# A change to a kernel

A Trainium2 kernel in Tile. Each change is traced through the code before it is run; then its result is given, and at the end why.

## The inputs

From the reference program:

~~~python
D_MODEL = 1024
BATCH = 1
SEQ = 256
DEPTH = 1
MEM_LEN = 256
HEAD_DIM = 64
N_HEADS = D_MODEL // HEAD_DIM
N_KV_GROUPS = 4
HEADS_PER_GROUP = N_HEADS // N_KV_GROUPS
CMP_BLOCK = 32
CMP_STRIDE = 16
SEL_BLOCK = 64
SEL_TOP_N = 16
WINDOW = 512
Q_BLOCK = 128
SEL_Q_CHUNK = 16
CONV_CH = D_MODEL
CONV_WIDTH = 31
X_HEADS = 4
X_HEAD_DIM = D_MODEL // X_HEADS
D_FF = int(math.ceil(8 * D_MODEL / 3 / 256)) * 256
REL_BUCKETS = 32
REL_MAX_DIST = 128
EPS = 1e-6
SPLIT_SIZES = (
    2 * CONV_CH,
    N_HEADS * HEAD_DIM,
    N_KV_GROUPS * HEAD_DIM,
    N_KV_GROUPS * HEAD_DIM,
    N_KV_GROUPS * HEAD_DIM,
    N_KV_GROUPS * HEAD_DIM,
    N_KV_GROUPS * HEAD_DIM,
    N_KV_GROUPS * HEAD_DIM,
    3 * N_HEADS,
    D_MODEL,
    D_MODEL,
)
N_IN = sum(SPLIT_SIZES)
SPLIT_POINTS = tuple(int(v) for v in np.cumsum(SPLIT_SIZES)[:-1])
kernel_name = "hybrid_conformer_nsa_block"
_drawn_inputs = setup_inputs
def setup_inputs(seed: int = 0) -> dict:
    key = jax.random.key(seed)
    ks = jax.random.split(key, 24)
    f32 = jnp.float32
    def nrm(k, shape, scale):
        return jax.random.normal(k, shape, f32) * scale
    def gain(k, shape):
        return 1.0 + 0.02 * jax.random.normal(k, shape, f32)
    return {
        "x": jax.random.normal(ks[0], (BATCH, SEQ, D_MODEL), f32),
        "mem": jax.random.normal(ks[1], (BATCH, MEM_LEN, D_MODEL), f32),
        "norm_mix_g": gain(ks[2], (DEPTH, D_MODEL)),
        "w_in": nrm(ks[3], (DEPTH, D_MODEL, N_IN), D_MODEL ** -0.5),
        "conv_dw_w": nrm(ks[4], (DEPTH, CONV_WIDTH, CONV_CH), CONV_WIDTH ** -0.5),
        "conv_dw_b": nrm(ks[5], (DEPTH, CONV_CH), 0.02),
        "conv_ln_g": gain(ks[6], (DEPTH, CONV_CH)),
        "conv_ln_b": nrm(ks[7], (DEPTH, CONV_CH), 0.02),
        "conv_pw_w": nrm(ks[8], (DEPTH, CONV_CH, D_MODEL), CONV_CH ** -0.5),
        "cmp_pos": nrm(ks[9], (DEPTH, 2, CMP_BLOCK, HEAD_DIM), 0.1),
        "cmp_w1": nrm(ks[10], (DEPTH, 2, CMP_BLOCK, HEAD_DIM, HEAD_DIM), (CMP_BLOCK * HEAD_DIM) ** -0.5),
        "cmp_w2": nrm(ks[11], (DEPTH, 2, HEAD_DIM, HEAD_DIM), HEAD_DIM ** -0.5),
        "w_out": nrm(ks[12], (DEPTH, D_MODEL, D_MODEL), D_MODEL ** -0.5),
        "norm_x_g": gain(ks[13], (DEPTH, D_MODEL)),
        "xq_w": nrm(ks[14], (DEPTH, D_MODEL, X_HEADS * X_HEAD_DIM), D_MODEL ** -0.5),
        "xkv_w": nrm(ks[15], (DEPTH, D_MODEL, 2 * X_HEADS * X_HEAD_DIM), D_MODEL ** -0.5),
        "xo_w": nrm(ks[16], (DEPTH, X_HEADS * X_HEAD_DIM, D_MODEL), (X_HEADS * X_HEAD_DIM) ** -0.5),
        "norm_ffn_g": gain(ks[17], (DEPTH, D_MODEL)),
        "ffn_in_w": nrm(ks[18], (DEPTH, D_MODEL, 2 * D_FF), D_MODEL ** -0.5),
        "ffn_out_w": nrm(ks[19], (DEPTH, D_FF, D_MODEL), D_FF ** -0.5),
        "rel_bias": nrm(ks[20], (REL_BUCKETS, N_HEADS), 0.5),
        "final_norm_g": gain(ks[21], (D_MODEL,)),
    }
def setup_inputs(seed=0):
    import zlib
    import numpy as np
    out = dict(_drawn_inputs(seed))
    spreads = {}
    factors = {'norm_mix_g': 6.244,
     'conv_dw_b': 11.177,
     'conv_ln_g': 20.724,
     'conv_ln_b': 21.775,
     'cmp_pos': 3.526,
     'norm_x_g': 142.515,
     'norm_ffn_g': 11.169,
     'final_norm_g': 20.835}
    for name, (base, spread) in spreads.items():
        noise = np.random.default_rng([zlib.crc32(name.encode()), seed]).standard_normal(out[name].shape)
        drawn = base * np.exp(spread * noise) if base else spread * noise
        out[name] = __import__('jax').numpy.asarray(drawn.astype(out[name].dtype))
    for name, factor in factors.items():
        out[name] = (out[name] * factor).astype(out[name].dtype)
    return out
~~~

## The kernel

This version passes the check below. Parts that the changes do not touch are left out, as marked.

~~~python
import math
from contextlib import ExitStack
from itertools import chain, islice
import concourse.bass as bass
import concourse.tile as tile
from concourse import mybir
from concourse._compat import with_exitstack
F32 = mybir.dt.float32
F32R = mybir.dt.float32r
AF = mybir.ActivationFunctionType
ALU = mybir.AluOpType
AX = mybir.AxisListType
P = 128
D = 1024
S = 256
NB = D // P
HEADS = 16
GROUPS = 4
HD = 64
TAPS = 31
PAD = TAPS - 1
D_FF = 2816
NF = D_FF // P
BUCKETS = 32
MAX_DIST = 128
EPS = 1e-6
BIG = 1e30
NCMP = 15
MIX = 6
ON_G = 16
FIRST, PERIODS, AFTER, LEFT = 6, (6, 7, 5, 5, 6, 5, 4, 2), 2, 2
WARM = 10
FAST, STEPS = 7, (7, 0, 1, 2, 8, 3, 4, 5, 6)
CHUNKS = (
    [f"k{j}" for j in range(4)] + [f"u{j}" for j in range(8)]
    + ["kc", "vc"] + [f"q{j}" for j in range(4)] + ["ks", "kw", "vs", "vw"]
    + [f"ga{j}" for j in range(4)] + [f"gc{j}" for j in range(4)]
    + [f"pw{j}" for j in range(4)] + [f"wo{j}" for j in range(4)]
# ... lines 39 to 41 left out
CHUNK_AT = {n: i for i, n in enumerate(CHUNKS)}
POOLED = CHUNKS[CHUNK_AT["u3"]:CHUNK_AT["gc0"]]
PP_GMIX, PP_GX, PP_GF, PP_GO, PP_LG, PP_LB, PP_DB = (NB * i for i in range(7))
PP_DW = 7 * NB
PP_POS = PP_DW + NB * TAPS
PP_SOP = PP_POS + 32
PP_W2K = PP_SOP + 32
PP_W2V = PP_W2K + P
PP_END = PP_W2V + HD
CP_ID, CP_CM, CP_HM = 0, P, P + 2
CP_GS = CP_HM + 8
CP_END = CP_GS + 3 * HEADS
def _buckets():
# ... lines 55 to 57 left out
    for n in range(S):
        if n < half:
            res.append(n)
            continue
        b = half
        while b < BUCKETS - 1 and n ** half >= half ** half * ratio ** (b + 1 - half):
            b += 1
        res.append(b)
    return res
def _groups():
    far = [S - 1 - (16 * n + 31) for n in range(16)]
    rows = [(_buckets()[d] + 1 if d >= 0 else 0) + 1 for d in far]
    groups, n = [], 0
    while n < 16:
        m = n
        while m < 16 and sum(rows[n:m + 1]) <= P:
            m += 1
        groups.append(list(range(n, m)))
        n = m
    return rows, groups
CROWS, CGROUPS = _groups()
RT_CB = 512
RT_END = RT_CB + 16 * HEADS
# ... lines 81 to 96 left out
):
    nc = tc.nc
    PSUM = bass.MemoryType.PSUM
    sb = ctx.enter_context(tc.tile_pool(name="sb", bufs=1))
    mmp = ctx.enter_context(tc.tile_pool(name="mmp", bufs=2, space=PSUM))
    axp = ctx.enter_context(tc.tile_pool(name="axp", bufs=1, space=PSUM))
    drp = ctx.enter_context(tc.tile_pool(name="drp", bufs=1, space=bass.MemoryType.DRAM))
    def long(name, slot, shape=(P, NB, S), dt=F32):
        return sb.tile(list(shape), dt, tag=f"L{slot}", name=name)
    def longs(names, slots, dt=F32R):
        return [long(n, i, dt=dt) for n, i in zip(names, slots)]
    def twin(name, dt=F32R, at=0):
        t = sb.tile([P, 2 * NB * S + 128], dt, tag="LL", name=name)[:, at:at + 2 * NB * S].rearrange("p (c k s) -> p c k s", c=2, k=NB)
        return t, t[:, 0], t[:, 1]
    def small(name, shape, dt=F32, tag=None, bufs=1):
        return sb.tile(shape, dt, tag=tag or name, name=name, bufs=bufs)
    def bank(name):
        four.append(0)
        if "s" in four[0] and len(four) % 2:
            return axp.tile([P, 2, S], F32, tag="s", name=name, bufs=2)
        return mmp.tile([P, 2, S], F32, tag="mm", name=name)
    four = ["s"]
    def aux(name, shape, tag, bufs):
        return axp.tile(shape, F32, tag=tag, name=name, bufs=bufs)
    def f(ap):
        return ap.bitcast(F32)
# ... lines 123 to 130 left out
    def roots(at):
        return nc.scalar.activation(table[:, at:at + 1], eps_t[:, 0:1], AF.Sqrt)
    ident = cpt[:, CP_ID:CP_ID + P]
    eps1, eps256 = eps_t[:, 0:1], eps_t[:, 1:2]
    def col(base, j):
        return ppt[:, base + j:base + j + 1]
# ... lines 137 to 155 left out
    def set_apart(name, tag, low=None):
        pair = []
        def hi():
            pair.append(sb.tile([P, 1024 + 64 if low else 2 * 1024 + 112], F32R, tag=tag, name=f"{name}h"))
            return pair[0][:, 0:1024 + 64]
        def lo():
            if low:
                return sb.tile([P, 1024 + 112], F32R, tag=low, name=f"{name}l")[:, 112:]
            return pair[0][:, 1024 + 112:]
        apart[name], aparts[name] = hi, lo
# ... lines 166 to 171 left out
    def behind(*marks):
        stack = ExitStack()
        for m in marks:
            stack.enter_context(tc.issue_after(m.ins))
        return stack
    loads, held = {}, {}
    def ahead(name, slot, pieces=(4, 4)):
        w = held[name] = long(f"{name}w", slot, (P, NB, 256))
        at = 0
        for n in pieces:
            nc.sync.dma_start(w[:, at:at + n], wst[CHUNK_AT[name]][:, at:at + n])
            at += n
    def raw(name, i):
        if name in held:
            return held[name][:, 4 * i:4 * i + 4]
        w = small(f"{name}_{i}", [P, 4, 256], tag="w", bufs=4)
        loads[f"{name}_{i}"] = nc.sync.dma_start(w, wst[CHUNK_AT[name]][:, 4 * i:4 * i + 4])
        return w
    def halved(name, i):
        return split(raw(name, i), [P, 4, 256], f"{name}_{i}")
    def half(src, name):
        if name in held:
            w = held[name]
        else:
            w = small(name, list(src.shape), tag="w", bufs=4)
        nc.sync.dma_start(w, src)
        return split(w, list(src.shape), name)
    def product(o, wh, wl, xh, xl, start, stop):
        nc.tensor.matmul(o, lhsT=wh, rhs=xh, start=start, stop=False)
        nc.tensor.matmul(o, lhsT=wh, rhs=xl, start=False, stop=False)
        nc.tensor.matmul(o, lhsT=wl, rhs=xh, start=False, stop=stop)
    last = []
    def in_line():
        return behind(*last)
    def rows(ps, w, x, i, nat=False, line=True):
        for row, (wi, xi) in enumerate(((0, 0), (0, 1), (1, 0))):
            for b in range(2):
                cs = slice(b * P, b * P + P)
                for k in range(4):
                    kb = 4 * i + k
                    lhsT, rhs = (x[xi][:, kb, cs], w[wi][:, k]) if nat else (w[wi][:, k, cs], x[xi][:, kb])
                    with in_line() if line else ExitStack():
                        mm = nc.tensor.matmul(ps[:, b], lhsT=lhsT, rhs=rhs, start=row + b + kb == 0, stop=kb == NB - 1 and row == 2 and b == 1)
            if line:
                last[:] = [mm]
            yield
    def sweep(*args, **kw):
        for _ in rows(*args, **kw):
            pass
    in_order = CHUNKS[CHUNK_AT["kc"]:CHUNK_AT["pw0"]]
    def gemm(name, x, nat=False):
        ps = bank(f"ps_{name}")
        for i in range(2):
            sweep(ps, halved(name, i), x, i, nat, name in in_order)
        return ps
    def gemm_nat(name, x):
        return gemm(name, x, True)
    def whole(name, x):
        ps = bank(f"ps_{name}")
        for i in range(2):
            w = raw(name, i)
            for k in range(4):
                kb = 4 * i + k
                for b in range(2):
                    cs = slice(b * P, b * P + P)
                    mm = nc.tensor.matmul(ps[:, b], lhsT=w[:, k, cs], rhs=x[:, kb], start=kb + b == 0, stop=kb == NB - 1 and b == 1)
        last[:] = [mm]
        return ps
    def by_halves(names, x):
        pss = [mmp.tile([P, 2, S], F32, tag="mm", name=f"ps_{n}") if j < 2 else aux(f"ps_{n}", [P, 2, S], "s", 2)
               for j, n in enumerate(names)]
        for i in range(2):
            for n, ps in zip(names, pss):
                sweep(ps, halved(n, i), x, i, line=False)
                if i:
                    yield n, ps
    def part(hi, lo, src):
        copy = nc.scalar.activation(hi, src, AF.Copy)
        low = nc.vector.tensor_tensor(out=lo, in0=src, in1=f(hi), op=ALU.subtract)
        return copy, low
    def folded(a, eng):
        n = a.shape[1]
        while n > 1:
            n //= 2
            eng.tensor_tensor(out=a[:, 0:n], in0=a[:, 0:n], in1=a[:, n:2 * n], op=ALU.add)
        return a[:, 0]
    def newton(v, name):
        I32 = mybir.dt.int32
        g, t = (small(f"{c}_{name}", [P, 2]) for c in ("nr", "nt"))
        nc.vector.tensor_scalar(out=t.bitcast(I32), in0=v.bitcast(I32), scalar1=1, scalar2=None, op0=ALU.arith_shift_right)
        nc.vector.tensor_scalar(out=g.bitcast(I32), in0=t.bitcast(I32), scalar1=-1.0, scalar2=float(0x5F3759DF), op0=ALU.mult,
                                op1=ALU.add)
        for _ in range(4):
            nc.gpsimd.tensor_tensor(out=t, in0=g, in1=g, op=ALU.mult)
            nc.gpsimd.tensor_tensor(out=t, in0=t, in1=v, op=ALU.mult)
            nc.gpsimd.tensor_scalar(out=t, in0=t, scalar1=-0.5, scalar2=1.5, op0=ALU.mult, op1=ALU.add)
            nc.gpsimd.tensor_tensor(out=g, in0=g, in1=t, op=ALU.mult)
        return g
    def rnorm(sq, name, scale=1.0, tag="o"):
        ps = aux(f"rn_{name}", [P, 2, 2], tag, 1)
        sqs = sq if isinstance(sq, list) else [sq]
        for i, sq in enumerate(sqs):
# ... lines 274 to 283 left out
    def spread(r, name, tag="o"):
        ps = aux(f"sp_{name}", [P, S], tag, 1)
        for tb in range(2):
            nc.tensor.matmul(ps[:, tb * P:tb * P + P], lhsT=r[:, tb:tb + 1].to_broadcast([P, P]), rhs=ident,
                             start=True, stop=True)
        return ps
    warm = aux("warm", [P, P], "o", 1)
    for _ in range(WARM):
        nc.tensor.matmul(warm, lhsT=ones, rhs=ones, start=True, stop=True)
    memh, meml, hh, hl, kxh, kxl = longs(("memh", "meml", "hh", "hl", "kxh", "kxl"), range(6))
    mem, h = (memh, meml), (hh, hl)
# ... lines 295 to 297 left out
    for at in range(0, NB, 2):
# ... lines 299 to 310 left out
    def kx(j):
        ps = gemm(f"k{j}", mem) if j else whole("k0", mem_t)
        with behind(*first["x3"] if j > 1 else ()):
            part(kxh[:, 2 * j:2 * j + 2], kxl[:, 2 * j:2 * j + 2], ps[:])
    kx(0)
    for i in range(2):
        hs = slice(4 * i, 4 * i + 4)
        part(memh[:, hs], meml[:, hs], mem_t[:, hs])
    kx(1)
    for i in range(2):
        hs = slice(4 * i, 4 * i + 4)
        nc.scalar.activation(sq[:, hs], xt_t[:, hs], AF.Square)
    for n in (4, 2):
# ... lines 324 to 326 left out
    for i in range(4):
        hs = slice(2 * i, 2 * i + 2)
        for kb in (2 * i, 2 * i + 1):
            vec = nc.vector.scalar_tensor_tensor(out=hf[:, kb], in0=xt_t[:, kb], scalar=col(PP_GMIX, kb),
# ... lines 331 to 343 left out
    def product_of(j, t, to):
        for i in range(2):
            nc.scalar.activation(to[:, i], vt[j + i][:, t:t + S], AF.Identity, scale=col(PP_DW + TAPS * (j + i), t),
                                 bias=col(PP_DB, j + i) if t == 0 else 0.0)
    def taps_v(j, ts, out):
        acc = aux(f"yp{j}", [P, 2, S], "pt", 2)
        product_of(j, ts[0], acc)
        for n, t in enumerate(ts[1:]):
# ... lines 352 to 375 left out
    def joined(j, other):
        nc.gpsimd.tensor_tensor(out=yt[:, j:j + 2], in0=yt[:, j:j + 2], in1=other, op=ALU.add)
        yield
    part67 = small("part67", [P, 2, S], tag="pr", bufs=4)
    taps = range(TAPS)
    def by_turns(a, b, alone):
        yield from islice(a, alone)
        for _ in a:
            yield
            yield next(b, None)
        yield from b
# ... lines 387 to 389 left out
    def convolve(n_v, n_g, *marks):
        here = tc.cur_priority
        tc.cur_priority = here + 1500
        with behind(*marks):
            for _ in range(n_v):
                next(on_v, None)
            for _ in range(n_g):
                next(on_g, None)
        tc.cur_priority = here
# ... lines 399 to 407 left out
    with behind(loads["u6_1"]):
        nc.sync.dma_start(relt, rel)
        nc.sync.dma_start(cbt, cb)
    rel_ps = aux("rel_ps", [P, 384], "s", 2)
    nc.tensor.matmul(rel_ps, lhsT=relt[:, 0:P], rhs=relt[:, P:512],
                     start=True, stop=True)
    nsc = small("nsc", [P, 2, HEADS, 16])
    cb_ps = aux("cb_ps", [P, 2, 16, HEADS], "s", 2)
    for qb in range(2):
        for i, ns in enumerate(CGROUPS):
            n0, n1 = ns[0], ns[-1] + 1
            nc.tensor.matmul(cb_ps[:, qb, n0:n1].rearrange("p n h -> p (n h)"), lhsT=cbt[:, i, qb * P:qb * P + P],
                             rhs=relt[:, RT_CB + 16 * n0:RT_CB + 16 * n1], start=True, stop=True)
    nc.scalar.activation(nsc, cb_ps.rearrange("p q n h -> p q h n"), AF.Copy)
    rel_sb = small("rel_sb", [HEADS, 384], tag="pr", bufs=4)
    nc.scalar.activation(rel_sb, rel_ps[:HEADS], AF.Copy)
    line = drp.tile([HEADS, 8, 384], F32, name="line")
    nc.sync.dma_start(line, rel_sb.unsqueeze(1).to_broadcast([HEADS, 8, 384]))
    row = line[:]
    def bias_of(hp):
        t = small(f"nb{hp}", [P, 2, S], tag="nb", bufs=2)
        for k in range(2):
            nc.sync.dma_start(t[:, k], bass.AP(tensor=row.tensor, offset=row.offset + 8 * 384 * (2 * hp + k) + P - 1,
                                               ap=[[384 - 16, 8], [-1, 16], [1, S]]))
        return t
# ... lines 433 to 456 left out
    def hidden():
        z_ps = aux("z_ps", [P, 64], "o", 1)
        for l in range(16):
            for kv in range(2):
# ... lines 461 to 469 left out
    def compressed():
        kc_ps = aux("kc_ps", [P, GROUPS, 16], "s0", 1)
        nc.tensor.matmul(kc_ps, lhsT=ppt[:, PP_W2K:PP_W2K + P], rhs=zz[:, 0, :64].rearrange("p (g n) -> p g n", g=GROUPS),
                         start=True, stop=True)
        part(kcp[:, :, 0], kcp[:, :, 1], kc_ps[:])
        vc_ps = aux("vc_ps", [P, 2, HD], "o", 1)
        for i in range(2):
            nc.tensor.matmul(vc_ps[:, i], lhsT=zz[:, 1, i * P:i * P + P], rhs=ppt[:, PP_W2V:PP_W2V + HD],
                             start=True, stop=True)
        nc.scalar.activation(vcs, vc_ps, AF.Copy)
    qt = twin("qt")[1:]
    for j in range(4):
# ... lines 482 to 485 left out
            act = nc.scalar.activation(q1[b][64:128], ps[64:128, b], AF.Copy, scale=-0.125)
        for b in range(2):
            nc.vector.scalar_tensor_tensor(out=q0[b][64:128], in0=ps[0:64, b], scalar=-0.125, in1=f(q0[b][0:64]),
                                           op0=ALU.mult, op1=ALU.subtract)
            vec = nc.vector.scalar_tensor_tensor(out=q1[b][0:64], in0=ps[64:128, b], scalar=-0.125, in1=f(q1[b][64:128]),
                                                 op0=ALU.mult, op1=ALU.subtract)
        convolve(8, 2, act, vec)
        with behind(*last):
            if j == 0:
                hidden()
            elif j == 2:
                compressed()
    kdh, kdl = (long(n, i, (P, GROUPS, 2, S), F32R) for n, i in (("kdh", 10), ("kdl", 14)))
    for br, name in enumerate(("ks", "kw")):
        ps = gemm(name, h)
        for lo, g in ((0, 0), (64, 1)):
            for to in (lo, 64 - lo):
                act = nc.scalar.activation(kdh[to:to + 64, g::2, br], ps[lo:lo + 64], AF.Copy)
        for lo, g in ((0, 0), (64, 1)):
            for to in (lo, 64 - lo):
                vec = nc.vector.tensor_tensor(out=kdl[to:to + 64, g::2, br], in0=ps[lo:lo + 64],
                                              in1=f(kdh[lo:lo + 64, g::2, br]), op=ALU.subtract)
        convolve(6, 1, act, vec)
    for br, name in enumerate(("vs", "vw")):
        ps = gemm_nat(name, h)
        act = nc.scalar.activation(vst[:, :, br], ps, AF.Copy)
        convolve(10, 1, act, splits[name + "_1"][1])
    ng = 3 * HEADS
    wg = small("wg", [P, NB, 64])
    nc.sync.dma_start(wg, wgn)
    g_ps = aux("g_ps", [P, S], "s0", 1)
    for kb in range(NB):
        nc.tensor.matmul(g_ps[64 * (kb % 2):64 * (kb % 2) + 64], lhsT=wg[:, kb], rhs=hf[:, kb], start=kb < 2, stop=kb >= NB - 2)
    sgn = small("sgn", [P, S], tag="sg", bufs=3)
    igd = small("igd", [P, HEADS, 2, 2])
    igc = small("igc", [P, 2, HEADS])
    convolve(8 * TAPS, TAPS, nc.scalar.activation(sgn, g_ps, AF.Copy))
    sga, sgc = longs(("sga", "sgc"), (11, 13), F32)
    ysum = small("ysum", [P, 2, S], tag="vw", bufs=4)
    def layer_norm_sum():
        nc.gpsimd.tensor_tensor(out=ysum, in0=yt[:, 0:2], in1=yt[:, 2:4], op=ALU.add)
        for j in (6, 4):
            nc.gpsimd.tensor_tensor(out=ysum, in0=ysum, in1=yt[:, j:j + 2], op=ALU.add)
        return folded(ysum, nc.gpsimd)
    def layer_norm_squares(total):
        mu = aux("mu", [P, S], "o", 1)
        nc.tensor.matmul(mu, lhsT=ones, rhs=total, start=True, stop=True)
        ssum = small("ssum", [P, 2, S], tag="vw", bufs=4)
        for j in range(0, NB, 2):
            js = slice(j, j + 2)
            nc.vector.tensor_tensor(out=yt[:, js], in0=yt[:, js], in1=mu.unsqueeze(1).to_broadcast([P, 2, S]),
                                    op=ALU.subtract)
            if j == 0:
                nc.scalar.activation(ssum, yt[:, js], AF.Square)
            else:
                sq2 = small(f"sq2_{j}", [P, 2, S], tag="vt", bufs=4)
                nc.scalar.activation(sq2, yt[:, js], AF.Square)
                nc.vector.tensor_tensor(out=ssum, in0=ssum, in1=sq2, op=ALU.add)
        return folded(ssum, nc.vector)
    def layer_norm_scale(r):
        rl = small("rl", [P, S], tag="sg", bufs=3)
        nc.scalar.activation(rl, spread(r, "l"), AF.Copy)
        for j in range(0, NB, 2):
            js = slice(j, j + 2)
            nc.vector.tensor_tensor(out=yt[:, js], in0=yt[:, js], in1=rl.unsqueeze(1).to_broadcast([P, 2, S]), op=ALU.mult)
    def gate(j, few=iter(())):
        ps = bank(f"ps_ga{j}")
        for i in range(2):
            for _ in rows(ps, halved(f"ga{j}", i), h, i):
                for _ in range(3):
                    next(few, None)
        return nc.scalar.activation(sga[:, 2 * j:2 * j + 2], ps, AF.Copy if j == 3 else AF.Sigmoid)
    sums = small("sums", [P, HEADS, 2, 2])
    sumc = small("sumc", [P, 2, HEADS])
    mins = small("mins", [P, HEADS, 2, 2])
    def qh(hd, qb):
        return qt[hd // 8][:, hd % 8, qb * P:qb * P + P]
    def compressed_scores():
        for qb in range(2):
            cs_ps = aux(f"cs_ps{qb}", [P, HEADS, 2, 16], "s", 2)
            for hd in range(HEADS):
                with in_line():
                    last[:] = [nc.tensor.matmul(cs_ps[:, hd], lhsT=qh(hd, qb), rhs=kcp[:, hd // 4], start=True, stop=True)]
                yield
            for i in range(2):
                nc.vector.tensor_tensor(out=nsc[:, qb], in0=cs_ps[:, :, i], in1=nsc[:, qb], op=ALU.add)
    few = compressed_scores()
    four[0] = ""
    gate(0, few)
    gate(1, few)
    for _ in few:
        pass
    gt_ps = aux("gt_ps", [P, 2, ng], "o", 1)
    for tb in range(2):
        nc.tensor.matmul(gt_ps[:, tb], lhsT=sgn[:, tb * P:tb * P + P], rhs=cpt[:, CP_GS:CP_GS + ng], start=tb == 0, stop=tb == 1)
    sgt = small("sgt", [P, 2, ng], tag="sg", bufs=3)
    nc.scalar.activation(sgt, gt_ps, AF.Sigmoid)
    nc.vector.reciprocal(igc, sgt[:, :, 0:HEADS])
    vec = nc.vector.reciprocal(igd.rearrange("p h t b -> p t b h"),
                               sgt[:, :, HEADS:3 * HEADS].rearrange("p t (b h) -> p t b h", b=2))
    hm = cpt[:, CP_HM:CP_HM + 8].unsqueeze(2).to_broadcast([P, 8, HD])
    with behind(vec):
        for i in range(2):
            nc.vector.tensor_tensor(out=vcm[:, 8 * i:8 * i + 8], in0=vcs[:, i].unsqueeze(1).to_broadcast([P, 8, HD]), in1=hm,
                                    op=ALU.mult)
    mark = gate(2)
    def compressed_weights(*marks):
        mc = small("mc", [P, 2, HEADS])
        with behind(*marks, mins_of[1]):
            nc.vector.tensor_reduce(out=mc, in_=nsc, axis=AX.X, op=ALU.min)
            nc.vector.tensor_tensor(out=nsc, in0=nsc, in1=mc.unsqueeze(3).to_broadcast([P, 2, HEADS, 16]), op=ALU.subtract)
            with behind(copies[0]):
                nc.scalar.activation(nsc, nsc, AF.Exp, scale=-1.0)
            nc.vector.tensor_reduce(out=sumc, in_=nsc, axis=AX.X, op=ALU.add)
            nc.vector.scalar_tensor_tensor(out=sumc, in0=sumc, scalar=1e-30, in1=igc, op0=ALU.max, op1=ALU.mult)
            nc.vector.reciprocal(sumc, sumc)
            nc.vector.tensor_tensor(out=sumc, in0=sumc, in1=cpt[:, CP_CM:CP_CM + 2].unsqueeze(2).to_broadcast([P, 2, HEADS]), op=ALU.mult)
            nc.vector.tensor_tensor(out=nsc, in0=nsc, in1=sumc.unsqueeze(3).to_broadcast([P, 2, HEADS, 16]), op=ALU.mult)
    def heads_of(hp):
        return 2 * hp, 2 * hp + 1
    def scores(hp):
        g = hp // 2
        nbp = bias_of(hp)
        s0 = aux(f"s0_{hp}", [P, 2, 2, P], "s0", 1)
        p0 = small(f"p0_{hp}", [P, 2, 2, P], tag="p0", bufs=2)
        s1s, p1 = [], []
        def later_half(hd):
            s1 = aux(f"s1_{hd}", [P, 2, S], "s", 2)
            with in_line():
                for i, t in enumerate((kdh, kdl)):
                    mm = nc.tensor.matmul(s1, lhsT=qh(hd, 1), rhs=t[:, g].rearrange("p b t -> p (b t)"), start=i == 0, stop=i == 1)
            last[:] = [mm]
            s1s.append(s1)
        later_half(2 * hp)
        for k, hd in enumerate(heads_of(hp)):
            with in_line():
                for i, t in enumerate((kdh, kdl)):
                    mm = nc.tensor.matmul(s0[:, k], lhsT=qh(hd, 0), rhs=t[:, g, :, 0:P], start=i == 0, stop=i == 1)
        last[:] = [mm]
        later_half(2 * hp + 1)
        for k, hd in enumerate(heads_of(hp)):
            for br in range(2):
                red = nc.vector.tensor_tensor_reduce(out=p0[:, k, br], in0=s0[:, k, br], in1=nbp[:, k, P:S], scale=1.0, scalar=3e38,
                                                     op0=ALU.add, op1=ALU.min, accum_out=mins[:, hd, 0, br:br + 1])
        for k, hd in enumerate(heads_of(hp)):
            p1.append(small(f"p1_{hd}", [P, 2, S], tag="pr", bufs=4))
            for br in range(2):
                with behind(red):
                    low = nc.vector.tensor_tensor_reduce(out=p1[k][:, br], in0=s1s[k][:, br], in1=nbp[:, k], scale=1.0, scalar=3e38,
                                                   op0=ALU.add, op1=ALU.min, accum_out=mins[:, hd, 1, br:br + 1])
        mins_of.append(low)
        if hp == 1:
            first["gc2_1"] = red,
        return p0, p1
    def weights(hp, p0, p1, *late):
        exp = []
        for qb in range(2):
            for k, hd in enumerate(heads_of(hp)):
                for br in range(2):
                    t = p1[k][:, br] if qb else p0[:, k, br]
                    with behind(*late) if qb else ExitStack():
                        exp.append(nc.scalar.activation(t, t, AF.Exp, scale=-1.0, bias=mins[:, hd, qb, br:br + 1],
                                                        accum_out=sums[:, hd, qb, br:br + 1]))
        sc = sums[:, 2 * hp:2 * hp + 2].rearrange("p h t b -> p (h t b)")
        nc.vector.scalar_tensor_tensor(out=sc, in0=sc, scalar=1e-30, in1=igd[:, 2 * hp:2 * hp + 2].rearrange("p h t b -> p (h t b)"),
                                       op0=ALU.max, op1=ALU.mult)
        nc.vector.reciprocal(sc, sc)
        for k, hd in enumerate(heads_of(hp)):
            for br in range(2):
                nc.vector.tensor_scalar(out=p1[k][:, br], in0=p1[k][:, br], scalar1=sums[:, hd, 1, br:br + 1],
                                        scalar2=None, op0=ALU.mult)
                norm = nc.vector.tensor_scalar(out=p0[:, k, br], in0=p0[:, k, br], scalar1=sums[:, hd, 0, br:br + 1],
                                               scalar2=None, op0=ALU.mult)
        return exp[-1], norm
    copies = []
    def turned(name, srcs):
        ps = aux(f"pt_{name}", [P, 4, P], *(("pt", 2) if name[0] == "a" else ("s0", 1)))
        with in_line():
            for i, src in enumerate(srcs):
                mm = nc.tensor.transpose(ps[:, i], src, ident)
        last[:] = [mm]
        t = small(f"ptt_{name}", [P, 4, P], tag="vt" if name[0] == "a" else "vw", bufs=4)
        copies.append(nc.scalar.activation(t, ps, AF.Copy))
        return t
    def output(g, turns):
        o_ps = aux(f"o_{g}", [P, 2, S], "o", 1)
        gs = slice(g * HD, g * HD + HD)
        with in_line():
            for i in range(2):
                hp = 2 * g + i
                mm = nc.tensor.matmul(o_ps[:, i], lhsT=vcm[:, 2 * hp:2 * hp + 2].rearrange("p h d -> p (h d)"),
                                      rhs=pct[:, hp // 4], start=i == 0, stop=False)
        last[:] = [mm]
        for i, (ta, tb) in enumerate(turns):
            for br in range(2):
                with in_line():
                    for k in range(2):
                        mm = nc.tensor.matmul(o_ps[HD * k:HD * k + HD, i, P:S], lhsT=vst[:, 1, br, gs], rhs=tb[:, 2 * k + br],
                                              start=False, stop=False)
                last[:] = [mm]
                with in_line():
                    for k in range(2):
                        mm = nc.tensor.matmul(o_ps[HD * k:HD * k + HD, i], lhsT=vst[:, 0, br, gs],
                                              rhs=ta[k][:, 2 * br:2 * br + 2].rearrange("p t q -> p (t q)"),
                                              start=False, stop=i + br == 2)
                last[:] = [mm]
        if g < 3:
            gated(g, o_ps)
        return o_ps
    def gated(g, o_ps):
        gs = slice(2 * g, 2 * g + 2)
        nc.vector.tensor_tensor(out=sga[:, gs], in0=o_ps, in1=sga[:, gs], op=ALU.mult)
    mins_of = []
    p = [scores(0)]
    late = gate(3)
    with behind(mark):
        exp = weights(0, *p[0], late)
    vxh, vxl = (long(n, i, (P, 2, D), F32R) for n, i in (("vxh", 2), ("vxl", 3)))
    def between():
        for name in [f"gc{j}" for j in range(4)] + [f"v{j}" for j in range(4)]:
            j, gc = int(name[-1]), name[0] == "g"
            ps = bank(f"ps_{name}")
            for i in range(2):
                for n, _ in enumerate(rows(ps, halved(name, i), h if gc else mem, i, not gc)):
                    if i and n == 2:
                        if gc:
                            nc.scalar.activation(sgc[:, 2 * j:2 * j + 2], ps, AF.Copy)
                        else:
                            part(vxh[:, :, 256 * j:256 * j + 256], vxl[:, :, 256 * j:256 * j + 256], ps[:])
                    yield
    work = between()
    def rest(n):
        for _ in range(n):
            next(work)
    total = layer_norm_sum()
    rest(FIRST)
    pct = small("pct", [P, 2, S], tag="vw", bufs=4)
    turns = []
    for hp, n in enumerate(PERIODS):
        if hp < 7:
            p.append(scores(hp + 1))
            with behind(*copies[-3:]):
                weights(hp + 1, *p[hp + 1])
        if hp == 2:
            pc_ps = aux("pc_ps", [P, 4, P], "pt", 2)
            with in_line():
                for qb in range(2):
                    for i in range(2):
                        mm = nc.tensor.transpose(pc_ps[:, 2 * i + qb], nsc[:, qb, 8 * i:8 * i + 8].rearrange("p h n -> p (h n)"), ident)
            last[:] = [mm]
            nc.scalar.activation(pct.rearrange("p i q -> p (i q)"), pc_ps.rearrange("p i q -> p (i q)"), AF.Copy)
        with behind(*last):
            if hp == 3:
                total = rnorm(total, "l")
            elif hp == 5:
                layer_norm_scale(total)
        rest(n - AFTER)
        if len(turns) == 2:
            output(hp // 2 - 1, turns)
            turns = []
        p0, p1 = p[hp]
        tb = turned(f"b{hp}", [p1[k][:, br, P:S] for k in range(2) for br in range(2)])
        ta = [turned(f"a{hd}", [q for br in range(2) for q in (p0[:, k, br], p1[k][:, br, 0:P])])
              for k, hd in enumerate(heads_of(hp))]
        turns.append((ta, tb))
        if hp == 0:
            compressed_weights(*exp[-2:])
# ... lines 753 to 755 left out
        if hp == 1:
            with behind(*last, *copies[-3:]):
                total = layer_norm_squares(total)
        rest(AFTER)
    rest(LEFT)
    last_o = output(3, turns)
    def pw(j):
        js = slice(2 * j, 2 * j + 2)
        nc.vector.tensor_tensor(out=sgc[:, js], in0=gemm(f"pw{j}", (zh, zl)), in1=sgc[:, js], op=ALU.mult)
    def silu_and_gate(first_mark, gate_mark):
        marks = [first_mark]
        for j in range(0, NB, 2):
            js = slice(j, j + 2)
            with behind(*marks[-2:]):
                for k in (j, j + 1):
                    nc.scalar.activation(yt[:, k], yt[:, k], AF.Silu, scale=col(PP_LG, k), bias=col(PP_LB, k))
                marks.append(part(zh[:, js], zl[:, js], yt[:, js])[0])
        with behind(marks[-1], gate_mark):
            nc.scalar.activation(sga[:, 6:8], sga[:, 6:8], AF.Sigmoid)
            gated(3, last_o)
            for j in range(4):
                js = slice(2 * j, 2 * j + 2)
                nc.scalar.activation(sgc[:, js], sgc[:, js], AF.Sigmoid)
    four[0] = "s"
# ... lines 780 to 784 left out
    for j in range(4):
        js = slice(2 * j, 2 * j + 2)
        nc.vector.tensor_tensor(out=sgc[:, js], in0=sgc[:, js], in1=sga[:, js], op=ALU.add)
        part(yh[:, js], yl[:, js], sgc[:, js])
    def residual(products, xin, gain, name, slots):
# ... lines 790 to 792 left out
        for j, (n, ps) in enumerate(products):
            js = slice(2 * j, 2 * j + 2)
            nc.vector.tensor_tensor(out=xo[:, js], in0=ps, in1=xin[:, js], op=ALU.add)
            s2 = small(f"s2_{n}", [P, 2, S], tag="pr", bufs=4)
# ... lines 797 to 822 left out
    def first_queries():
        pss = [bank(f"ps_xq{j}") for j in range(2)]
        for i in range(2):
            for j, ps in enumerate(pss):
                sweep(ps, halved(f"xq{j}", i), xg, i)
        return pss
    def cross_queries(j):
        ps = pss[j] if j < 2 else gemm(f"xq{j}", xg)
        queries[j] = [small(f"xq{c}{j}", [P, 2 * S + 48], F32R, tag="vt", bufs=4)[:, 48:].rearrange("p (d s) -> p d s", d=2) for c in "hl"]
        marks = part(queries[j][0][:], queries[j][1][:], ps[:])
        if j == 1:
            first["xo0_0"] = first["xo0_1"] = marks
        if j == 0:
            first["xq3_1"] = marks
    def cross_scores(j):
        qh_, ql_ = queries[j]
        s_ps = aux(f"xs{j}", [P, 2, S], "s", 2)
        for xi, yi in ((0, 0), (0, 1), (1, 0)):
            for qb in range(2):
                cs = slice(qb * P, qb * P + P)
                for db in range(2):
                    mm = nc.tensor.matmul(s_ps[:, qb], lhsT=(qh_, ql_)[xi][:, db, cs], rhs=(kxh, kxl)[yi][:, 2 * j + db],
                                          start=xi + yi + qb + db == 0, stop=xi + qb + db == 3)
        last[:] = [mm]
        nc.vector.tensor_reduce(out=xmax[:, j], in_=s_ps, axis=AX.X, op=ALU.max)
        nc.vector.scalar_tensor_tensor(out=xneg[:, j], in0=xmax[:, j], scalar=-1.0, in1=r16, op0=ALU.mult, op1=ALU.mult)
        px = small(f"px{j}", [P, 2, S], tag="pr", bufs=4)
        for qb in range(2):
            nc.scalar.activation(px[:, qb], s_ps[:, qb], AF.Exp, scale=r16[:, qb:qb + 1], bias=xneg[:, j, qb:qb + 1],
                                 accum_out=xsum[:, j, qb:qb + 1])
        nc.vector.reciprocal(xsum[:, j], xsum[:, j])
        for qb in range(2):
            nc.vector.tensor_scalar(out=px[:, qb], in0=px[:, qb], scalar1=xsum[:, j, qb:qb + 1], scalar2=None,
                                    op0=ALU.mult)
        pt = aux(f"xpt{j}", [P, 2, S], "pt", 2)
        for mb in range(2):
            for qb in range(2):
                nc.tensor.transpose(pt[:, mb, qb * P:qb * P + P], px[:, qb, mb * P:mb * P + P], ident)
        js = slice(2 * j, 2 * j + 2)
        part(pxh[:, js], pxl[:, js], pt[:])
    def cross_output(j):
        o_ps = aux(f"xo_ps{j}", [P, 2, S], ("o", "s0")[j % 2], 1)
        for xi, yi in ((0, 0), (1, 0), (0, 1)):
            for db in range(2):
                cs = slice(256 * j + db * P, 256 * j + db * P + P)
                for mb in range(2):
                    mm = nc.tensor.matmul(o_ps[:, db], lhsT=(vxh, vxl)[xi][:, mb, cs], rhs=(pxh, pxl)[yi][:, 2 * j + mb],
                                          start=xi + yi + db + mb == 0, stop=yi + db + mb == 3)
        last[:] = [mm]
        js = slice(2 * j, 2 * j + 2)
        part(oxh[:, js], oxl[:, js], o_ps[:])
    pss = first_queries()
    for j in range(3):
        cross_queries(j)
        if j == 0:
            with in_line():
                r16 = rnorm(acc1, "2", 256.0)
        cross_scores(j)
    cross_queries(3)
    for j in range(2):
        cross_output(j)
    with in_line():
        cross_scores(3)
    tail_mark = last[:]
    cross_output(2)
    cross_output(3)
    def later_half(names, x):
        pss = [bank(f"ps_{n}") if j < 2 else aux(f"ps_{n}", [P, 2, S], "s", 2) for j, n in enumerate(names)]
        parts = {}
        for n, ps in zip(names, pss):
            for i in range(2):
                parts[n, i] = halved(n, i)
                if i == 0 or n == names[-1]:
                    with behind(*tail_mark) if n == names[0] else ExitStack():
                        sweep(ps, parts[n, i], x, i, line=False)
            if n == names[2]:
                for ks in ((0, 1), (2, 3)):
                    for m, qs in zip(names[:3], pss):
                        for row, (wi, xi) in enumerate(((0, 0), (0, 1), (1, 0))):
                            for b in range(2):
                                cs = slice(b * P, b * P + P)
                                for k in ks:
                                    nc.tensor.matmul(qs[:, b], lhsT=parts[m, 1][wi][:, k, cs], rhs=x[xi][:, 4 + k], start=False,
                                                     stop=k == 3 and row == 2 and b == 1)
                        if ks[1] == 3:
                            yield m, qs
        yield names[-1], pss[-1]
    x2, fg, acc2 = residual(later_half([f"xo{j}" for j in range(4)], (oxh, oxl)), x1, PP_GF, "2", (10,))
    rf = small("rf", [P, S], tag="vw", bufs=4)
    nc.scalar.activation(rf, spread(rnorm(acc2, "3"), "3"), AF.Copy)
# ... lines 913 to 920 left out
    def left_sums(i, a, b):
        sd = small(f"sd{i}", [P, 4, P], tag="pr", bufs=4)
        lo, hi = slice(0, P), slice(P, S)
        for n, x, y, op in ((0, a[:, hi], b[:, hi], ALU.add), (1, a[:, lo], a[:, hi], ALU.subtract),
                            (2, sd[:, 0], a[:, lo], ALU.subtract), (3, b[:, lo], sd[:, 2], ALU.subtract)):
            nc.vector.tensor_tensor(out=sd[:, n], in0=x, in1=y, op=op)
        k = 2 * i
        part(uh[k // 6][:, k % 6, hi], ul[k // 6][:, k % 6, hi], sd[:, 0])
        part(sums_of[0][i], sums_of[1][i], sd[:, 1:4])
    def residual_first():
        banks = [[aux(f"fo{c}_{tb}", [P, 512], t, n) for tb, (t, n) in enumerate(ts)]
                 for c, ts in enumerate(((("pt", 2), ("pt", 2)), (("o", 1), ("s0", 1))))]
        for c in range(2):
            for tb in range(2):
                for k in range(4):
                    nc.tensor.matmul(banks[c][tb][:, k * P:k * P + P], lhsT=x2[:, 4 * c + k, tb * P:tb * P + P], rhs=ident,
                                     is_transpose=True, start=k == 0, stop=False)
        return banks
    raw_of, dif_of = {}, {}
    def pair_raw(i):
        r = raw_of[i] = long(f"for{i}", (14, 9)[i % 2], (P, 4, 512))
        for c in range(2):
            nc.sync.dma_start(r[:, 2 * c:2 * c + 2], wfo[c, :, 2 * i:2 * i + 2])
    early = []
    def early_blocks():
        r = raw_of[0]
        for n, tags in ((0, ("nb", "nb")), (1, ("nsc", "wg")), (3, ("vw", "vw"))):
            hi, lo = (small(f"foe{c}{n}", [P, 512], F32R, tag=t, bufs={"nb": 2, "vw": 4}.get(t, 1)) for c, t in zip("hl", tags))
            part(hi[:], lo[:], r[:, n])
            early.append((hi, lo))
    def pair_sums(i):
        r = raw_of[i]
        t = dif_of[i] = long(f"fot{i}", (10, 0)[i % 2], (P, 4, 512))
        for n, x, y in ((slice(0, 2), r[:, 2:4], r[:, 0:4:2]), (2, r[:, 3], t[:, 0]), (3, r[:, 1], t[:, 2])):
            nc.vector.tensor_tensor(out=t[:, n], in0=x, in1=y, op=ALU.subtract)
    gf = long("gf", 11, (P, 2, 512))
# ... lines 957 to 959 left out
    for j in range(NF):
# ... lines 961 to 965 left out
        nc.vector.tensor_tensor(out=sl, in0=sl, in1=ab[:, 1], op=ALU.mult)
        at = slice(0, P) if j < 2 * FAST and j % 2 == 0 else slice(0, S)
        part(uh[j // 6][:, j % 6, at], ul[j // 6][:, j % 6, at], sl[:, at])
        if j < 2 * FAST and j % 2:
            left_sums(j // 2, before, sl)
        before = sl
# ... lines 972 to 983 left out
    ss, rr = small("ss", [P, 2, 3]), small("rr", [P, 2])
    wide = slice(0, 512)
    own = [accs[0][0], accs[1][0], accs[0][1]]
    shared = []
    def plain_raw(i, c):
        w = small(f"fo{c}_{i}", [P, 2, 512], tag="w", bufs=4)
        nc.sync.dma_start(w, wfo[c, :, 2 * i:2 * i + 2])
        return split(w, [P, 2, 512], f"fo{c}_{i}")
    def u_of(kb, tb):
        return [u[kb // 6][:, kb % 6, tb * P:tb * P + P] for u in (uh, ul)]
    def three(o, t, w, start=False, stop=False, cs=wide):
        for n, (x, y) in enumerate(((0, 0), (1, 0), (0, 1))):
            mm = nc.tensor.matmul(o[:, cs], lhsT=t[x], rhs=w[y][:, cs], start=start and n == 0, stop=stop and n == 2)
        return mm
    def of(pair, k):
        return [w[:, k] for w in pair]
    def plain(c, tb, ws, i, stop=False, cs=wide, to=None):
        for k in range(2):
            mm = three(accs[c][tb] if to is None else to, u_of(2 * i + k, tb), of(ws[c], k),
                       to is not None and i == ends[0] and k == 0, stop and k == 1, cs)
        return mm
    def fast_step(i):
# ... lines 1006 to 1017 left out
        ta, tb = (split(dif_of[i][:, n:n + 2], [P, 2, 512], f"fot{n}{i}") for n in (0, 2))
        a11, a12, a22, s1 = u_of(2 * i, 0), u_of(2 * i + 1, 0), u_of(2 * i + 1, 1), u_of(2 * i, 1)
        s3, s2, s4 = ([x[i][:, n] for x in sums_of] for n in range(3))
        if not shared:
            shared[:] = ([mmp.tile([P, 512], F32, tag="mm", name=f"fos{n}") for n in range(2)]
                         + [aux(f"fos{n}", [P, 512], "s", 2) for n in range(2, 4)])
        start, stop = i == 0, i == FAST - 1
        three(own[0], a12, b21)
        three(own[1], s4, b22)
        for n, (x, w) in enumerate(((a11, b11), (s1, of(ta, 0)), (s3, of(ta, 1)), (s2, of(tb, 0)))):
            three(shared[n], x, w, start, stop)
        three(own[2], a22, of(tb, 1))
# ... lines 1030 to 1039 left out
    for c in range(2):
        for i in ends:
            rest[i].append(plain_raw(i, c))
    xs = long("xs", 9, (P, 2, 2, 512))
    p1, p5, p7, p6 = shared
    nc.scalar.activation(xs[:, 0, 0], p1, AF.Copy)
    nc.vector.tensor_tensor(out=x3[:, 1, 1], in0=p6, in1=xs[:, 0, 0], op=ALU.add)
    nc.vector.tensor_tensor(out=xs[:, 1, 0], in0=p7, in1=x3[:, 1, 1], op=ALU.add)
# ... lines 1048 to 1050 left out
    def total(tb, c, ps, cs=wide):
        nc.vector.tensor_tensor(out=xs[:, tb, c, cs], in0=ps[:, cs], in1=xs[:, tb, c, cs], op=ALU.add)
    def square(tb, c, cs, at):
        nc.scalar.activation(p1[:, cs], xs[:, tb, c, cs], AF.Square, accum_out=ss[:, tb, at:at + 1])
    def gained(tb, c, cs):
        return (nc.vector if c else nc.gpsimd).tensor_tensor(out=x3[:, tb, c, cs], in0=xs[:, tb, c, cs], in1=gf[:, c, cs], op=ALU.mult)
    def root(tb, at):
        nc.scalar.activation(rr[:, tb:tb + 1], ss[:, tb, at:at + 1], AF.Sqrt, scale=1.0 / D, bias=ss[:, tb, 0:1])
        r = rr[:, tb:tb + 1]
        nc.vector.reciprocal(r, r)
        return r
    def to_dram(eng, tb, c):
        eng.dma_start(out[tb * P:tb * P + P, 512 * c:512 * c + 512], x3[:, tb, c])
    def mean(tb, *more):
        nc.vector.tensor_scalar(out=ss[:, tb, 0:1], in0=ss[:, tb, 0:1], scalar1=1.0 / D, scalar2=EPS, op0=ALU.mult, op1=ALU.add)
    done = []
    for c in range(2):
        for tb in range(2):
            last_one = c == 1 and tb == 1
            for cs in (slice(0, 256), slice(256, 512)) if last_one else (wide,):
                to = None if not last_one else p7 if cs.start else p5
                with behind(*done[-1:] if last_one else ()):
                    for i in ends:
                        mm = plain(c, tb, rest[i], i, stop=i == ends[-1], cs=cs, to=to)
                done.append(mm)
                total(tb, c, accs[c][tb] if to is None else to, cs)
                if not last_one:
# ... lines 1078 to 1098 left out
    both = x3[:, 1].rearrange("p c n -> p (c n)")
# ... lines 1100 to 1103 left out
_OUTS = [((S, D), "float32")]
def kernel(**inputs):
# ... lines 1106 to 1110 left out
    x = {n: _np.asarray(v) for n, v in inputs.items()}
    def rows(w):
        return w.reshape(-1, P, w.shape[-1]).transpose(1, 0, 2)
    def feat(v):
        return v.reshape(NB, P).T
    win, xkv, fin = rows(x["w_in"][0]), rows(x["xkv_w"][0]), rows(x["ffn_in_w"][0])
    pw, wo, xq, xo = (rows(x[n][0]) for n in ("conv_pw_w", "w_out", "xq_w", "xo_w"))
    def two(w, a, b):
        return _np.concatenate([w[:, :, a:a + P], w[:, :, b:b + P]], axis=2)
    src = {}
    for j in range(4):
        c = slice(256 * j, 256 * j + 256)
        src[f"k{j}"], src[f"v{j}"] = xkv[:, :, :D][:, :, c], xkv[:, :, D:][:, :, c]
        src[f"q{j}"] = win[:, :, 2048:3072][:, :, c]
        src[f"gc{j}"], src[f"ga{j}"] = win[:, :, 4656:5680][:, :, c], win[:, :, 5680:6704][:, :, c]
        src[f"pw{j}"], src[f"wo{j}"], src[f"xq{j}"], src[f"xo{j}"] = pw[:, :, c], wo[:, :, c], xq[:, :, c], xo[:, :, c]
    for j in range(8):
        src[f"u{j}"] = two(win, P * j, D + P * j)
    for i, n in enumerate(("kc", "vc", "ks", "vs", "kw", "vw")):
        src[n] = win[:, :, 3072 + 256 * i:3328 + 256 * i]
    for j in range(NF):
        src[f"f{j}"] = two(fin, P * j, D_FF + P * j)
    wst = _np.stack([src[n] for n in CHUNKS])
    fo = rows(x["ffn_out_w"][0])
    wfo = _np.stack([fo[:, :, 512 * c:512 * c + 512] for c in range(2)])
    gfo = _np.broadcast_to(x["final_norm_g"].reshape(1, 2, 512), (P, 2, 512))
# ... lines 1137 to 1152 left out
    for p in range(P):
        for qb in range(2):
            cp[p, CP_CM + qb] = float(P * qb + p >= 31)
        cp[p, CP_HM + p // 16] = 1.0
        if p % 64 < 3 * HEADS:
# ... lines 1158 to 1167 left out
        at = 0
# ... lines 1169 to 1179 left out
    ins = {
        "xt": rows(x["x"][0].T), "memt": rows(x["mem"][0].T), "wst": wst, "wgn": _np.pad(win[:, :, 4608:4656], ((0, 0), (0, 0), (0, 16))),
        "wfo": wfo, "gfo": gfo, "w1": w1, "pp": pp, "cp": cp, "rel": rel, "cb": cb,
    }
    nc = _bacc.Bacc("TRN2", target_bir_lowering=False, num_devices=1, dynamic_dma_scratch_size=1024)
    arrays, args = {}, []
    for name, a in ins.items():
        a = _np.ascontiguousarray(a)
        arrays[f"in_{name}_dram"] = a
        args.append(nc.dram_tensor(f"in_{name}_dram", a.shape, _mybir.dt.from_np(a.dtype), kind="ExternalInput").ap())
    for i, (shape, dtype) in enumerate(_OUTS):
        dt = _mybir.dt.from_np(_np.dtype(dtype))
        args.append(nc.dram_tensor(f"out_{i}_dram", shape, dt, kind="ExternalOutput").ap())
    with _tile.TileContext(nc, schedule_with_timeline_sim=True) as tc:
        tile_hybrid_block(tc, *args)
    r = _run(nc, [arrays], core_ids=[0])
# ... lines 1196 to 1198 left out
~~~

## The check

Each version is built for the chip and then run in the instruction-level simulator with its race detector on. The run must end, and the outputs must be finite and agree with the reference within bounds. A version can fail by a data race, a semaphore race, a deadlock, NaN or inf, wrong values, a read of memory that it has not written, or a refusal by the build. The simulator fills memory that was never written with NaN and refuses most reads of bytes that still belong to an earlier tile. Tile gives a tile its slot at its first write; tiles of one tag take their slots in the order in which the code first writes them, while other ready work may be reordered; a deadlock over slots is found when the kernel is built. The race detector takes semaphore waits and drains, with what follows from them, as order. Queue order serves between TensorE's matmuls and transposes, except in the row-tile case below; on another engine it does not order a compute instruction's write after an earlier compute instruction's read, whatever the distance. It also counts as data races, when nothing orders them, two engines on one PSUM bank and 32-partition quadrant, reads included; two matmuls from different row tiles of one tiling mode into one bank and quadrant; and two Pool instructions in which different Q7 cores both read or both write the same 16 partitions, the cores being counted from each operand's start partition. A wait on an engine's compute instruction covers its earlier compute instructions. Most reads of SBUF or PSUM bytes last written under another tensor's name are refused, padding included.

## Change 1, to the kernel above

~~~diff
--- before.py
+++ after.py
@@ -608,21 +608,19 @@
         nbp = bias_of(hp)
         s0 = aux(f"s0_{hp}", [P, 2, 2, P], "s0", 1)
         p0 = small(f"p0_{hp}", [P, 2, 2, P], tag="p0", bufs=2)
-        s1s, p1 = [], []
-        def later_half(hd):
-            s1 = aux(f"s1_{hd}", [P, 2, S], "s", 2)
-            with in_line():
-                for i, t in enumerate((kdh, kdl)):
-                    mm = nc.tensor.matmul(s1, lhsT=qh(hd, 1), rhs=t[:, g].rearrange("p b t -> p (b t)"), start=i == 0, stop=i == 1)
-            last[:] = [mm]
-            s1s.append(s1)
-        later_half(2 * hp)
-        for k, hd in enumerate(heads_of(hp)):
-            with in_line():
-                for i, t in enumerate((kdh, kdl)):
-                    mm = nc.tensor.matmul(s0[:, k], lhsT=qh(hd, 0), rhs=t[:, g, :, 0:P], start=i == 0, stop=i == 1)
+        s1s = [aux(f"s1_{hd}", [P, 2, S], "s", 2) for hd in heads_of(hp)]
+        p1 = []
+        def against(t, k, qb, rows=slice(0, P), **kw):
+            o, keys = (s1s[k].rearrange("p b t -> p (b t)"), t[rows, g].rearrange("p b t -> p (b t)")) if qb else (s0[:, k], t[rows, g, :, 0:P])
+            return nc.tensor.matmul(o, lhsT=qh(2 * hp + k, qb)[rows], rhs=keys, **kw)
+        with in_line():
+            for k, qb in ((0, 1), (0, 0), (1, 0), (1, 1)):
+                against(kdh, k, qb, start=qb == 1 or k == 0, stop=False)
+            for k in range(2):
+                against(kdl, k, 0, start=False, stop=k == 1)
+            for k in range(2):
+                mm = against(kdl, k, 1, slice(64 * k, 64 * k + 64), start=False, stop=True)
         last[:] = [mm]
-        later_half(2 * hp + 1)
         for k, hd in enumerate(heads_of(hp)):
             for br in range(2):
                 red = nc.vector.tensor_tensor_reduce(out=p0[:, k, br], in0=s0[:, k, br], in1=nbp[:, k, P:S], scale=1.0, scalar=3e38,
~~~

### Trace

1. The diff has one hunk, inside `scores(hp)`.
- `later_half` is removed. Both `s1_{hd}` tiles (tag "s", 2 slots, [P,2,256] fp32 = 2 KiB, one bank each) are now declared up front.
- The new helper `against` takes `rows` and flattens the `s1` output to [P,512].
- The matmul order becomes four `kdh` products (s1[0], s0[:,0], s0[:,1], s1[1]), then two `kdl` products into `s0`, then two `kdl` products into `s1` with only 64 contraction rows.
- The start flags on `s0` change, and one `in_line()` block replaces four.

2. Contents of the q operand. `qh(hd, qb)` is `qt[hd // 8][:, hd % 8, ...]`, shape [128,128]. The printed lines give the layout:
- `q1[b][64:128]` is a Copy of `ps[64:128, b]` scaled by -0.125 into an F32R tile, which is the high part.
- `q1[b][0:64] = -0.125*ps[64:128] - q1[b][64:128]` is the low part.
- `q0[b][64:128] = -0.125*ps[0:64] - q0[b][0:64]` is the low part, so `q0[b][0:64]` is the high part.

So q0 holds high on rows 0:64 and q1 holds high on rows 64:128. The lines that bind `q0` and `q1` to `qt` slots are left out (482 to 485).

3. Which head is q0? `ps` is the product for chunk `q{j}`, columns 256j to 256j+255. Block b on partitions 0:64 is columns 256j+128b to +63, which is head 4j+2b and even. Partitions 64:128 hold head 4j+2b+1. q0 is built from `ps[0:64]`, so it carries the even head, and q1 carries the odd head. The passing code reads head `hd` at slot `hd % 8` and gets correct results, so slot `2*hp` must hold the even head's data and slot `2*hp+1` the odd head's. Thus k=0 has high on rows 0:64 and k=1 has high on rows 64:128.

4. Contents of the key operands. `kdh[to:to+64, g::2, br]` is written for `to in (lo, 64 - lo)`, so both halves receive the same high part. `kdl` is written in the same way on both halves. The full-K product therefore gives (qh+ql)·kh + (qh+ql)·kl.

5. Does the 64-row `kdl` product keep the right term? For k=0, `slice(0,64)` selects the high q rows against `kdl[0:64]`. For k=1, `slice(64,128)` selects the high q rows against `kdl[64:128]`. Each keeps qh·kl and drops only ql·kl. The helper `product` in the kernel forms hh, hl and lh and omits the same term, whose size is the product of two rounding residuals. Had the halves been swapped, qh·kl would be lost, but step 3 shows they are not swapped.

6. Indices over the loop.
- hp=0: g=0, heads 0 and 1, `qt[0][:,0]` and `qt[0][:,1]`.
- hp=4: g=2, heads 8 and 9, `qt[1][:,0]` and `qt[1][:,1]`.
- hp=7: g=3, heads 14 and 15, `qt[1][:,6]` and `qt[1][:,7]`.

`2*hp+k` equals the old `hd`. `t[rows, g]` is [rows,2,256], flattened to 512 columns. `t[rows, g, :, 0:P]` is the same view as before, with `rows` covering all 128 partitions.

7. Written-bits on `s0`, one bank of [P,2,2,128] fp32. The start expression `qb == 1 or k == 0` gives True for (0,1), True for (0,0), False for (1,0) and True for (1,1).
- `s0[:,0]` with start clears the bits of the whole bank on all four quadrants (M=128), then sets columns 0–255.
- `s0[:,1]` without start finds columns 256–511 clear and overwrites them.
- The two `kdl` products find the bits set and add.

The Trainium skill, "PSUM — Partial Sum Buffer", gives this idiom: the flag goes on the first matmul in the bank only, with disjoint columns.

8. Can (1,0) run before (0,0)? All the instructions sit under `behind(*last)`, which orders them after `last` and not among themselves. Both write tile `s0`. Tile's bank tracking gives two TensorE instructions on one bank of a tensor queue order, and matmuls complete in program order. The write order in the code is (0,0), (1,0), then the two adds, so the clear comes first. The starts on `s1s[0]` and `s1s[1]` hit other banks, since live tiles have disjoint banks, and leave the `s0` bits alone.

9. Written-bits on `s1`. Each bank gets one start matmul over 512 columns and one accumulating matmul over the same 512 columns on 128 partitions. The reduced K does not change the output partitions, because lhsT is [64,128] and M stays 128.

10. Row tiles: do two of them meet in one bank? The K=64 matmuls sit at rows 0 and 64 of one tiling mode. k=0 writes `s1s[0]` and k=1 writes `s1s[1]`, which are two live tiles and hence two banks, so the row-tile conflict does not arise between them.
- Within each bank, the earlier matmul is the full 128-row `kdh` product, a different tiling mode, so queue order serves.
- Across trips the tag has 2 slots, so a slot could pass from a k=0 tile to a k=1 tile. Reuse waits for the tile's release, which depends on the VectorE `tensor_tensor_reduce` reading `s1s[k]`. That read waits by semaphore on the K=64 matmul, so old and new writes are ordered through waits.

11. Operand legality. lhsT and rhs both start at partition 64·k. The Trainium skill, "TensorE: Matmul & The Clock Gate", requires the row position to match where both operands start, at 0/32/64/96, and 0 and 64 qualify. The output starts at partition 0 and spans one bank. Both operands are F32R, as before. Whether the builder accepts an F32R matmul at row position 64 with K=64, the Trainium skill does not say. This remains a residual risk of refusal.

12. Slots and deadlock. First writes on tag "s" remain s1[even] then s1[odd], with `s0` between them, matching the old order.
- What is new is that the stop of s1[even] comes in program order after the first write of s1[odd], so both slots may be needed together.
- Before the change, both tiles were already live together. The `s1` reduces run `behind(red)`, which depends on `s0` alone, and s1[odd] needs only the previous trip's s1 tile to be released.
- Those releases depend on VectorE reduces issued in the previous `scores`, which need nothing from this trip.
- Before `scores(0)`, `cs_ps0` and `cs_ps1` are released by the `nsc` adds. `four[0] = ""` keeps `bank` off tag "s" during this phase, so no third tile holds a slot, and no cycle forms.

13. Removed ordering. The intermediate `last[:]` updates were NoSync edges between TensorE instructions and carried no data wait. `last` now holds the k=1 K=64 matmul. Work placed behind it might pass other matmuls of this block, but it writes other tiles whose dependencies Tile tracks. All bytes read (`qt`, `kdh`, `kdl`) are written under the same names before the first read, and no space is added.

14. Weighing. No fault is certain on any schedule. The riskiest new access is the pair of K=64 row-tile matmuls. It is closed by `s1s = [aux(f"s1_{hd}", [P, 2, S], "s", 2) ...]`, which gives each its own bank, and by the q layout of step 3 for the values. What remains possible is a build refusal of the tiled F32R matmul first, then a race report between tiling modes. The forecast is a pass.

Verdict before the run: it passes the check (chance of passing: 80 in 100).

### Result

The version passed the check. It also gave the right result on a Trainium2 chip.

## Why change 1 passed

A near version failed with a data race:

~~~text
PsumBankConflict: PSUM bank conflict (core 0): PE WRITE(s0_0_2228) and the earlier PE WRITE(s0_0_2228) both use PSUM bank 7, partitions 0-31, and nothing orders them: the earlier instruction is PE instruction #1276 and engine PE is only synchronized with PE instructions through #1212. PSUM collision: two Tensor Engine matmuls from different row tiles (stationary operands at SBUF partitions 64 and 0, tiling mode 64x128) write the same PSUM bank quadrant (partitions 0-127 and 0-127) without ordering. The PE array runs different row tiles of one tiling mode concurrently; on trn2 this is NRT error 1004 (PSUM_COLLISION) at 4 or more fp32 columns per matmul and silently wrong sums at 1-2 columns.
[cut]
~~~

From that version to this one:

~~~diff
--- before.py
+++ after.py
@@ -617,6 +617,8 @@
             for k, qb in ((0, 1), (0, 0), (1, 0), (1, 1)):
                 against(kdh, k, qb, start=qb == 1 or k == 0, stop=False)
-            for k, qb in ((0, 1), (1, 0), (1, 1), (0, 0)):
-                mm = against(kdl, k, qb, slice(64 * k, 64 * k + 64), start=False, stop=qb == 1 or k == 0)
+            for k in range(2):
+                against(kdl, k, 0, start=False, stop=k == 1)
+            for k in range(2):
+                mm = against(kdl, k, 1, slice(64 * k, 64 * k + 64), start=False, stop=True)
         last[:] = [mm]
         for k, hd in enumerate(heads_of(hp)):
~~~

The exposed place is the 64-row `kdl` product. `slice(64 * k, 64 * k + 64)` puts the operands at partitions 0 and 64, two row tiles of one tiling mode. The deciding rule comes from the near version's message and from the Trainium skill, "PSUM — Partial Sum Buffer", which agree: two row tiles of one tiling mode writing one bank and quadrant collide, and queue order does not separate them.

The near version cut all four `kdl` products to 64 rows. Its pairs `(1, 0)` and `(0, 0)` wrote `s0[:, 1]` and `s0[:, 0]`: disjoint columns, but one bank, since [P, 2, 2, P] fp32 is 2 KiB per partition. The message names both writes as `s0_0_2228`, bank 7, stationary operands at partitions 64 and 0, mode 64x128.

Here `against(kdl, k, 0, start=False, stop=k == 1)` keeps all 128 rows for `s0`, as the kernel before the change did, so queue order serves. The 64-row pair writes only `s1s[0]` and `s1s[1]`, two live tiles in two banks.

The values hold because rows 0:64 of the even head and rows 64:128 of the odd head carry the high part of q; only low times low is dropped, as in `product`. `start=qb == 1 or k == 0` clears the bits of `s0` once.

The trace in hindsight. Step 10 decided it: the 64-row pair lands in two banks; steps 3, 5 and 7 closed values and written-bits. One clause is too strong: in step 12 `red` depends not on `s0` alone but also on `nbp`, which it reads, and on a slot for `p0`; the change touches neither, so the conclusion stands. Step 3 rested on the left-out binding of `q0` and `q1` to `qt`, inferred from the old kernel's correct results. Step 10 did not state that `s0` stays safe because its `kdl` products keep 128 rows, the line that separates the two versions. The result settles step 11's doubt, as the build accepts a 64-row F32R matmul at partition 64, and step 14's doubt about a race report between tiling modes. The chip run also gave the right result.

To carry over. When a change cuts matmuls to a slice of the contraction rows, list the PSUM bank and quadrants that each start partition writes: two row tiles of one tiling mode may not share a bank and quadrant without a wait or an explicit drain between them, even on disjoint columns. Check also that each slice selects the rows holding the term meant to be kept.
